# A change to a kernel

A Trainium2 kernel in raw Bass for eight cores. Each change is traced through the code before it is run; then its result is given, and at the end why.

## The inputs

From the reference program:

~~~python
D_MODEL = 1024
BATCH = 8
SEQ = 2048
DEPTH = 1
DEC_BATCH = 128
DEC_SEQ = 8
PAST_LEN = 16384
PAGE_SIZE = 128
D_CONV = D_MODEL
CONV_WIDTH = 3
POOL_WINDOWS = (2, 4, 8, 16)
N_POOL_GROUPS = len(POOL_WINDOWS)
D_POOL = D_MODEL
POOL_GROUP = D_POOL // N_POOL_GROUPS
POOL_BUF = max(POOL_WINDOWS) - 1
D_FF = 4 * D_MODEL
D_IN_ALL = 3 * D_CONV + D_POOL + 2 * D_MODEL
EPS = 1e-6
kernel_name = "gated_conv_pool_hybrid_step"
def setup_inputs(seed: int = 0) -> dict:
    key = jax.random.key(seed)
    ks = jax.random.split(key, 16)
    n = jax.random.normal
    f32 = jnp.float32
    return {
        "x_prompt": n(ks[0], (BATCH, SEQ, D_MODEL), f32),
        "x_sample": n(ks[1], (DEC_BATCH, DEC_SEQ, D_MODEL), f32),
        "state_conv": n(ks[2], (DEPTH, DEC_BATCH, CONV_WIDTH - 1, D_CONV), f32),
        "state_pool": n(ks[3], (DEPTH, DEC_BATCH, POOL_BUF, D_POOL), f32),
        "g_pre_mix": 1.0 + 0.05 * n(ks[4], (DEPTH, D_MODEL), f32),
        "w_in": n(ks[5], (DEPTH, D_MODEL, D_IN_ALL), f32) * D_MODEL ** -0.5,
        "b_gate": 0.1 * n(ks[6], (DEPTH, 2 * D_MODEL), f32),
        "w_conv": n(ks[7], (DEPTH, CONV_WIDTH, D_CONV), f32) * CONV_WIDTH ** -0.5,
        "w_out_conv": n(ks[8], (DEPTH, D_CONV, D_MODEL), f32) * D_CONV ** -0.5,
        "w_pool_group": n(ks[9], (DEPTH, N_POOL_GROUPS, POOL_GROUP, POOL_GROUP), f32) * POOL_GROUP ** -0.5,
        "pool_scale": 1.0 + 0.05 * n(ks[10], (DEPTH, D_POOL), f32),
        "w_o": n(ks[11], (DEPTH, D_MODEL, D_MODEL), f32) * D_MODEL ** -0.5,
        "g_post_mix": 1.0 + 0.05 * n(ks[12], (DEPTH, D_MODEL), f32),
        "g_pre_mlp": 1.0 + 0.05 * n(ks[13], (DEPTH, D_MODEL), f32),
        "w_up": n(ks[14], (DEPTH, D_MODEL, D_FF), f32) * D_MODEL ** -0.5,
        "w_down": n(ks[15], (DEPTH, D_FF, D_MODEL), f32) * D_FF ** -0.5,
        "g_post_mlp": 1.0 + 0.05 * n(jax.random.fold_in(key, 99), (DEPTH, D_MODEL), f32),
    }
~~~

## The kernel

This version passes the check below. Parts that the changes do not touch are left out, as marked.

~~~python
import numpy as np
from contextlib import ExitStack
import concourse.bass as bass
import concourse.mybir as mybir
from concourse.bass_utils import run_bass_kernel_spmd
F32 = mybir.dt.float32
BF16 = mybir.dt.bfloat16
ALU = mybir.AluOpType
AF = mybir.ActivationFunctionType
SZ = {F32: 4, BF16: 2}
D = 1024
KC = 8
DFF = 4096
EPS = 1e-6
NCORES = 8
POOL_W = (2, 4, 8, 16)
def _prod(xs):
    r = 1
    for x in xs:
        r *= int(x)
    return r
class _Op:
    __slots__ = ("eng", "fn", "deps", "signal", "pos", "dma", "name", "sig", "wait_val")
    def __init__(self, eng, fn, name):
        self.eng = eng
        self.fn = fn
        self.deps = set()
        self.signal = True
        self.pos = None
        self.dma = None
        self.name = name
        self.sig = None
        self.wait_val = None
class Prog:
    ENG = ("pe", "act", "dve", "pool", "sp")
    def __init__(self, nc):
        self.nc = nc
        self.engs = {"pe": nc.tensor, "act": nc.scalar, "dve": nc.vector,
                     "pool": nc.gpsimd, "sp": nc.sync}
        self.streams = {e: [] for e in self.ENG}
        self.recs = {}
        self.dma_cnt = {}
        self.out_dmas = []
# ... lines 44 to 56 left out
        def rec(base, ds):
            if not ds:
                return [(base, base + esz)]
            inner = esz + sum((c - 1) * s_ for s_, c in ds[1:])
            s0, c0 = ds[0]
            if s0 >= 2 * inner and c0 <= 32:
                out = []
                for i in range(c0):
                    out += rec(base + i * s0, ds[1:])
                return out
            return [(base, base + esz + sum((c - 1) * s_ for s_, c in ds))]
# ... lines 68 to 71 left out
    def _acc(self, op, ap, is_write):
        iv = self._iv(ap)
        if iv is None:
            return
        key, ivs, p0, p1 = iv
        if key == "PS":
            ivs = sorted({(b * 2048, b * 2048 + 2048) for lo, hi in ivs for b in range(lo // 2048, (hi - 1) // 2048 + 1)})
            p0, p1 = 0, 128
        for (lo, hi) in ivs:
            self._acc1(op, key, lo, hi, p0, p1, is_write)
# ... lines 82 to 100 left out
    def add(self, eng, fn, reads=(), writes=(), signal=True, name="", dma=None):
        op = _Op(eng, fn, name)
        op.signal = signal
        op.dma = dma
        for ap in reads:
            if ap is not None and not isinstance(ap, (int, float)):
                self._acc(op, ap, False)
        for ap in writes:
            self._acc(op, ap, True)
        op.pos = len(self.streams[eng])
        self.streams[eng].append(op)
        return op
    def dma(self, q, out, in_, semkey, name="", is_output=False, deps=(), **kw):
        cnt = self.dma_cnt.get(semkey, 0) + 16
        self.dma_cnt[semkey] = cnt
        op = self.add(q, lambda e: e.dma_start(out=out, in_=in_, **kw), reads=[in_], writes=[out],
                      name=name, dma=(semkey, cnt))
        op.deps.update(deps)
        if is_output:
            self.out_dmas.append(op)
        return op
    def mm(self, out, lhsT, rhs, start, stop, signal=None, chain=False):
        sig = stop if signal is None else signal
        kw = dict(skip_group_check=True) if chain else {}
        return self.add("pe", lambda e: e.matmul(out, lhsT, rhs, start=start, stop=stop, **kw),
                        reads=[lhsT, rhs], writes=[out], signal=sig, name="mm")
    def tr(self, out, in_, ident, signal=True):
        return self.add("pe", lambda e: e.transpose(out, in_, ident), reads=[in_, ident], writes=[out],
                        signal=signal, name="tr")
    def act(self, out, in_, func, bias=None, scale=None, accum_out=None, name="act"):
        kw = {}
        if bias is not None:
            kw["bias"] = bias
        if scale is not None:
            kw["scale"] = scale
        if accum_out is not None:
            kw["accum_out"] = accum_out
        rd = [in_] + [x for x in (bias, scale) if x is not None and not isinstance(x, (int, float))]
        wr = [out] + ([accum_out] if accum_out is not None else [])
        return self.add("act", lambda e: e.activation(out, in_, func, **kw), reads=rd, writes=wr, name=name)
    def tt(self, eng, out, in0, in1, op, name="tt"):
        return self.add(eng, lambda e: e.tensor_tensor(out, in0, in1, op), reads=[in0, in1], writes=[out], name=name)
    def ts(self, eng, out, in0, s1, s2, op0, op1=None, name="ts"):
        rd = [in0] + [x for x in (s1, s2) if x is not None and not isinstance(x, (int, float))]
        if op1 is None:
            return self.add(eng, lambda e: e.tensor_scalar(out, in0, s1, s2, op0), reads=rd, writes=[out], name=name)
        return self.add(eng, lambda e: e.tensor_scalar(out, in0, s1, s2, op0, op1), reads=rd, writes=[out], name=name)
    def stt(self, eng, out, in0, scalar, in1, op0, op1, name="stt"):
        rd = [in0, in1] + ([scalar] if not isinstance(scalar, (int, float)) else [])
        return self.add(eng, lambda e: e.scalar_tensor_tensor(out, in0, scalar, in1, op0, op1),
                        reads=rd, writes=[out], name=name)
    def copy(self, eng, out, in_, name="copy"):
        if eng == "act":
            return self.act(out, in_, AF.Identity, name=name)
        return self.add(eng, lambda e: e.tensor_copy(out, in_), reads=[in_], writes=[out], name=name)
    def memset(self, eng, out, val, name="memset"):
        return self.add(eng, lambda e: e.memset(out, val), writes=[out], name=name)
    def emit(self, stack):
        nc = self.nc
        sems = {}
        for e in ("pe", "act", "dve", "pool"):
            sems[e] = stack.enter_context(nc.semaphore("s_" + e))
        for k in self.dma_cnt:
            sems[("dma", k)] = stack.enter_context(nc.semaphore("d_" + str(k)))
# ... lines 165 to 206 left out
                        ins.then_inc(sems[("dma", op.dma[0])], 16)
# ... lines 208 to 224 left out
T = 2176
NP = 2048
NT = 17
TGS = [(0, 512, "p"), (512, 512, "p"), (1024, 512, "p"), (1536, 512, "p"), (2048, 128, "s")]
HTG = [(0, 1), (2, 3, 4)]
HBASE = [0, 1024]
NSEQ = 16
O_H = 0
O_A = 34816
O_PL = O_A + 18432
O_T = O_PL + 9216
O_SPT = O_T + 24832
O_M = O_SPT + 7680
O_S = O_M + 18432
AR_BYTES = 210112
NCH = 33
O_W = 138432
LOW = 8
O_WPG = O_W + NCH * 2048
# ... lines 244 to 269 left out
def build_program():
    nc = bass.Bass("TRN2", target_bir_lowering=False)
    P = Prog(nc)
    def din(name, shape):
        return nc.dram_tensor(name, list(shape), F32, kind="ExternalInput").ap()
    def dout(name, shape):
        return nc.dram_tensor(name, list(shape), F32, kind="ExternalOutput").ap()
# ... lines 277 to 299 left out
    x1_d = nc.dram_tensor("x1_d", [NT, 128, D], F32, kind="Internal").ap()
    def xsrc(i):
        return x_p[i * 128:(i + 1) * 128, :] if i < 16 else x_s[:, :]
    def ydst(i):
        return y_p[i * 128:(i + 1) * 128, :] if i < 16 else y_s[:, :]
    stack = ExitStack()
    with stack:
        sb = lambda name, shape, dt: stack.enter_context(nc.sbuf_tensor(name, shape, dt))
        AR = sb("AR", [128, AR_BYTES // 2], BF16)
        IDB = sb("IDB", [128, 128], BF16)
        CS = sb("CS", [128, 72], F32)
        STT_ = sb("STAT", [128, 64], F32)
        ZO = sb("ZO", [128, KC, 2], F32)
        UO = sb("UO", [128, KC, 15], F32)
        SCT = sb("SCT", [128, KC, 32], F32)
        FAC = sb("FAC", [128, 5, 16], F32)
        PS = stack.enter_context(nc.psum_tensor("PS", [128, 8, 512], F32))
        def arv(off, dt, shape):
            return _view(AR, off, dt, shape)
        HH = [arv(O_H, BF16, [KC, 1024]), arv(O_H + 16384, BF16, [KC, 1152])]
        WPG = arv(O_WPG, BF16, [4, 2, 256])
        def hk(k, a, b):
            hf = 0 if a < 1024 else 1
            return HH[hf][:, k, a - HBASE[hf]:b - HBASE[hf]]
        def h_tile(i):
            hf = 0 if i < 8 else 1
            l = i * 128 - HBASE[hf]
            return HH[hf][:, :, l:l + 128]
# ... lines 328 to 331 left out
        def cs(col, n=1):
            return CS[:, col:col + n]
        stat_ctr = [0]
        def stat():
            i = stat_ctr[0] % 63
            stat_ctr[0] += 1
            return STT_[:, i:i + 1]
        clock = [0]
        bank_used = [0] * 8
        def touch(b):
            clock[0] += 1
            bank_used[b] = clock[0]
        def bank():
            b = min((i for i in range(8) if i not in held), key=lambda i: bank_used[i])
            touch(b)
            return b
        held = set()
        def grab():
            b = bank()
            held.add(b)
            return b
        def drop(b):
            held.discard(b)
            touch(b)
        def bank2():
            b = min(range(0, 8, 2), key=lambda i: max(bank_used[i], bank_used[i + 1]))
            touch(b)
            touch(b + 1)
            return b
        def pair(b):
            return bass.AP(PS, b * 512, [[4096, 128], [1, D]])
        ctr = {}
        def rot(key, n):
            i = ctr.get(key, 0) % n
            ctr[key] = ctr.get(key, 0) + 1
            return i
        def rstd_from(ss):
            P.act(ss, ss, AF.Sqrt, bias=cs(C_EPS), scale=1.0 / D, name="sqrt")
            P.add("dve", lambda e: e.reciprocal(ss, ss), reads=[ss], writes=[ss], name="rstd")
            return ss
        def bcast(v):
            return bass.AP(v.tensor, 0, [[0, 128], [1, D]])
        steps = []
        loads = {}
        def step(w, fn):
            steps.append({"w": w, "f": fn})
        XSB = [O_M + i * 4096 for i in range(11)] + [O_M + i * 4096 for i in (5, 6, 7)] + \
              [O_M + i * 4096 for i in (11, 12, 13)]
        XS = [arv(b_, F32, [D]) for b_ in XSB]
        XSN = [arv(b_, BF16, [D]) for b_ in XSB]
        GM = arv(O_PL, F32, [D])
        Z = [arv(O_T + i * 4112, F32, [1028]) for i in range(2)]
        ZX = arv(O_SPT, F32, [1028])
        ZSX = [arv(O_T + 8224 + i * 640, F32, [16, 10]) for i in range(2)]
        XV = [arv(O_T + 9504 + i * 2048, F32, [512]) for i in range(2)]
        TCV = [arv(O_T + 13600 + i * 2048, F32, [512]) for i in range(2)]
        XN = [arv(O_T + 17696 + i * 2048, BF16, [D]) for i in range(3)]
        UC = [arv(O_T + i * 2112, F32, [527]) for i in range(3)]
        S1 = [arv(O_T + 6336 + i * 2048, F32, [512]) for i in range(2)]
        S2 = [arv(O_T + 10432 + i * 2048, F32, [512]) for i in range(2)]
        USX = [arv(O_T + 14528 + i * 1472, F32, [16, 23]) for i in range(2)]
        TMPC = arv(O_T + 17472, F32, [16])
        PB = arv(O_T + 17536, F32, [527])
        QB = arv(O_T + 19648, F32, [527])
        PSX = arv(O_T + 21760, F32, [16, 23])
        QSX = arv(O_T + 23232, F32, [16, 23])
        SPT = arv(O_SPT, F32, [KC, 240])
        o = O_S + 5376
        XR_, MT_, HN_ = [], [], []
        XR_.append([arv(o + i * 4096, F32, [D]) for i in range(3)])
        MT_.append([o + 12288, O_S])
        HN_.append([arv(o + 24576 + i * 2048, BF16, [D]) for i in range(5)])
        GPM = arv(o + 16384, F32, [D])
        GPL = arv(o + 20480, F32, [D])
        XR_.append([arv(b_, F32, [D]) for b_ in (143360, 147456, 76992, 81088, 85184, 55296)])
        MT_.append([68800, O_S])
        HN_.append([arv(b_, BF16, [D]) for b_ in (89280, 91328, 72896, 74944)])
        assert o + 24576 + 5 * 2048 <= O_W + LOW * 2048
        def chunk(key, c):
            base = O_W + (W.window[key] + c) * 2048
            return arv(base, BF16, [KC, 128])
        def block(key):
            return arv(O_W + W.window[key] * 2048, BF16, [KC, 512])
        P.dma("act", CS[:, 0:64], consts, "const")
        xload = {}
        def load_x(i, deps=()):
            xload[i] = P.dma("sp", XS[i], xsrc(i), "x%d" % (i % 11), name="xload", deps=deps)
        IDF = arv(O_T + 9504, F32, [128])
        P.memset("pool", IDF, 0.0)
        P.add("pool", lambda e: e.affine_select(out=IDF, in_=IDF, compare_op=ALU.not_equal, fill=1.0, base=0,
                                                pattern=[[-1, 128]], channel_multiplier=1),
              reads=[IDF], writes=[IDF], name="ident")
        P.add("pool", lambda e: e.iota(FAC[:, 4, :], pattern=[[1, 16]], base=1, channel_multiplier=0,
                                       allow_small_or_imprecise_dtypes=True),
              writes=[FAC[:, 4, :]], name="iota")
# ... lines 427 to 429 left out
        def late_setup():
            for g, w in enumerate(POOL_W):
                P.ts("dve", FAC[:, g, :], FAC[:, 4, :], float(w), None, ALU.min)
                P.add("dve", lambda e, g=g: e.reciprocal(FAC[:, g, :], FAC[:, g, :]),
                      reads=[FAC[:, g, :]], writes=[FAC[:, g, :]], name="recip")
                P.ts("dve", FAC[:, g, :], FAC[:, g, :], float(w), None, ALU.mult)
                P.ts("dve", cs(C_PS + 2 * g, 2), cs(C_PS + 2 * g, 2), 1.0 / w, None, ALU.mult)
            P.dma("sp", SCT[:, :, :], st_conv, "stc", name="stload")
        def to_hT(src, i, gcol):
            b = bank()
            pb = PS[:, b, :].bitcast(BF16)
            for k in range(KC):
                P.tr(pb[:, k * 128:(k + 1) * 128], src[:, k * 128:(k + 1) * 128], IDB[:, :], signal=(k == KC - 1))
            gb = bass.AP(CS, gcol, [[72, 128], [1, KC], [0, 128]])
            P.tt("dve", h_tile(i), pb.rearrange("p (k t) -> p k t", t=128), gb, ALU.mult,
                 name="evacT")
            touch(b)
        def x_norm(i, eng="dve"):
            x = XS[i]
            ss = stat()
            P.act(XN[i % 3], x, AF.Square, accum_out=ss, name="sq")
            rstd_from(ss)
            if i < 8:
                P.ts(eng, XN[i % 3], x, ss, None, ALU.mult, name="xn")
            else:
                P.stt("dve", XSN[i], x, ss, GM, ALU.mult, ALU.mult, name="xn")
        def xpose(src, i, key):
            cnt = P.dma_cnt[key] = P.dma_cnt.get(key, 0) + 16
            dst = h_tile(i)
            P.add("sp", lambda e: e.dma_start_transpose(out=dst, in_=src), reads=[src], writes=[dst], name="xpose",
                  dma=(key, cnt))
        def x_tr(i):
            to_hT(XN[i % 3], i, C_GM)
# ... lines 463 to 469 left out
        def a_keys(h, j):
            return [("a", h, j, c) for c in range(3)] if h == 0 else [("a", h, j)]
        def a_mm(j, tg, banks, cols=None, cset=(0, 1, 2)):
            h = 0 if tg < 2 else 1
            c0, n, kind = TGS[tg]
            lo, hi = cols or (0, n)
            for c in cset:
                wt = chunk(("a", 0, j, c), 0) if h == 0 else chunk(("a", h, j), c)
                for k in range(KC):
                    P.mm(PS[:, banks[c], lo:hi], wt[:, k, :], hk(k, c0 + lo, c0 + hi), start=(k == 0), stop=(k == KC - 1))
        def a_ew(j, tg, banks):
# ... lines 481 to 511 left out
            elif tg in (1, 3):
                P.copy("act", ZO[:, j, :], zb[:, 1024:1026])
        def a_unit(j, tg, pre=(), post=()):
            def f():
                for fn in pre:
                    fn()
                banks = (bank(), bank(), bank())
                a_mm(j, tg, banks)
                a_ew(j, tg, banks)
                for fn in post:
                    fn()
            step(a_keys(0 if tg < 2 else 1, j), f)
        def warm(n):
            b = bank()
            wide = bass.AP(IDB, 0, [[128, 128], [0, 4], [1, 128]])
            for i in range(n):
                P.mm(PS[:, b, :].rearrange("p (a t) -> p a t", t=128), IDB[:, :], wide, start=True, stop=True,
                     signal=(i == n - 1))
# ... lines 530 to 550 left out
        def head2():
            bk = (bank(), bank(), bank())
            a_mm(1, 0, bk)
            x_norm(4, "pool")
            a_ew(1, 0, bk)
            x_norm(5, "pool")
        step(a_keys(0, 1), head2)
        def head3():
            bk = (bank(), bank(), bank())
            a_mm(2, 0, bk)
            x_tr(4)
            x_tr(5)
            x_norm(6, "pool")
            a_ew(2, 0, bk)
            x_norm(7, "pool")
        step(a_keys(0, 2), head3)
        def head4():
            bk = [(bank(), bank(), bank()) for _ in range(2)]
            for s in range(4):
                for j in range(2):
                    a_mm(j, 1, bk[j], (s * 128, s * 128 + 128))
                if s < 2:
                    x_tr(6 + s)
            for j in range(2):
                a_ew(j, 1, bk[j])
# ... lines 576 to 579 left out
        for n_ in range(9):
            x_at[n_] = (8 + n_,)
        for n_, (j, tg) in enumerate(order):
# ... lines 583 to 596 left out
        def u_unit(j, tg):
# ... lines 598 to 627 left out
            E = 15 + nn
# ... lines 629 to 655 left out
        def m_unit(m, tg):
# ... lines 657 to 669 left out
            si = rot("sg", 2)
            s1, s2 = S1[si][:, 0:n], S2[si][:, 0:n]
            P.act(s1, PS[:, b1, 0:n], AF.Sigmoid, bias=cs(C_BG + m), name="sig1")
            P.act(s2, PS[:, b2, 0:n], AF.Sigmoid, bias=cs(C_BG + 8 + m), name="sig2")
            P.tt("dve", s1, PS[:, bA, 0:n], s1, ALU.mult, name="mA")
            P.stt("dve", s2, PS[:, bB, 0:n], cs(C_PS + m), s2, ALU.mult, ALU.mult, name="mB")
            P.tt("dve", mgT[:, m, l0:l0 + n], s1, s2, ALU.add, name="merge")
            for b in (b1, b2, bA, bB):
                touch(b)
# ... lines 679 to 687 left out
                        def f(m=m, tg=tg, g=g, mm_=mm_):
                            m_unit(m, tg)
                            if g < 3:
                                u_unit(2 * g + 2 + mm_, tg)
                        step([("m", h, m)] + ([("u", h, g + 1)] if g < 3 else []), f)
        for nh in range(2):
            loads[("o", nh)] = dict(n=4, at=LOW + 4 * nh)
        O_KEYS = [("o", 0), ("o", 1)]
        def s_buf(i):
            v = 0 if i < 8 else 1
            return (XR_[v][i % 3 if i < 8 else (i - 8) % 6], arv(MT_[v][i % 2], F32, [D]), arv(MT_[v][i % 2], BF16, [D]),
                    HN_[v][i % len(HN_[v])])
        def load_xr(i):
            P.dma("sp", s_buf(i)[0], xsrc(i), "xr%d" % (i % 6), name="xreload")
        s_bank = {}
        x1_store = {}
        def s_mm(i):
            l = i * 128 - HBASE[0 if i < 8 else 1]
            b2 = bank2()
            for nh in range(2):
                wo = block(("o", nh))
                for k in range(KC):
                    P.mm(PS[:, b2 + nh, :], mgT[:, k, l:l + 128], wo[:, k, :], start=(k == 0), stop=(k == KC - 1))
            s_bank[i] = b2
        def s_b1(i):
            b2 = s_bank.pop(i)
            pm = pair(b2)
            ss = stat()
            xr, mt, mtj, hn = s_buf(i)
            P.act(mtj, pm, AF.Square, accum_out=ss, name="sq_mix")
            rstd_from(ss)
            P.stt("dve", mt, pm, ss, GPM, ALU.mult, ALU.mult, name="mixn")
            touch(b2)
            touch(b2 + 1)
            P.tt("pool", xr, mt, xr, ALU.add, name="x1")
        def s_b2(i):
            x1, mt, mtj, hn = s_buf(i)
            x1_store[i] = P.dma("sp", x1_d[i, :, :], x1, "x1s%d" % (i % 6), name="x1store")
            ss = stat()
            P.act(hn, x1, AF.Square, accum_out=ss, name="sq_x1")
            rstd_from(ss)
            P.stt("dve", hn, x1, ss, GPL, ALU.mult, ALU.mult, name="hn")
            nx = i + 3 if i < 8 else i + 6
            if (i < 8 and nx < 8) or (i >= 8 and nx < NT):
                load_xr(nx)
            xpose(hn, i, "ts%d" % (i % 6))
        def after(s_, fn):
            f = steps[s_]["f"]
            steps[s_]["f"] = lambda: (f(), fn())
        n0 = len(steps)
        phase_b(0)
        def b0_vectors():
            P.dma("sp", GPM, bcast(g_post_mix), "gpm")
            P.dma("sp", GPL, bcast(g_pre_mlp), "gpl")
            for i in range(3):
                load_xr(i)
        f0 = steps[n0]["f"]
        steps[n0]["f"] = lambda: (P.dma("sp", SPT[:, :, :], st_pool, "stp", name="stload"), f0())
        for i in range(8, NT):
            after(n0 + i - 7, lambda i=i: xpose(XSN[i], i, "tx%d" % (i % 9)))
        after(n0 + 12, b0_vectors)
        for j in range(8):
            for n_, tg in enumerate(HTG[1]):
                pre, post, w = [], [], a_keys(1, j)
                if n_ == 0:
                    post = [lambda j=j: s_mm(j)]
                    post += [lambda j=j: s_b1(j)]
                    w = w + O_KEYS
                elif n_ == 1:
                    post = [lambda j=j: s_b2(j)]
                a_unit(j, tg, pre, post)
                steps[-1]["w"] = w
        n1 = len(steps)
        phase_b(1)
        n_b = len(steps)
        def b_tail():
            b_last()
            for t in range(8, 13):
                load_xr(t)
        after(n_b - 7, b_tail)
        def b_last():
            P.dma("sp", ncp, ZO[:, :, :], "so0", is_output=True)
            P.dma("sp", npp, UO[:, :, :], "so1", is_output=True)
            P.dma("sp", ncs, SCT[:, :, :], "so2", is_output=True)
            P.dma("sp", nps, SPT[:, :, :], "so3", is_output=True)
        HT = [list(range(0, 8)), list(range(8, 16))]
        SMP = 16
        mlp_loads = {}
        def at_step(s, fn):
            mlp_loads.setdefault(s, []).append(fn)
        O_Y = 100352
        W0, W1, W2, W3 = (144576 + i * 16384 for i in range(4))
        LAY = [
            dict(ts=118784, u=[100352 + i * 2048 for i in range(9)],
                 raw=[171200 + i * 6144 for i in range(3)], a22=[189632 + i * 2048 for i in range(4)],
                 ws=[[197824 + e * 6144 + i * 2048 for i in range(3)] for e in range(2)], s1=None,
                 b=[W0, W2, W1, W3], t1=[116736 + i * 4096 for i in range(4)],
                 cr2=[133120 + i * 2048 for i in range(4)], cl2=[67584 + i * 2048 for i in range(4)]),
            dict(ts=O_Y, u=[W1 + i * 2048 for i in range(8)] + [189632],
                 raw=[W3, W3 + 6144, W0], a22=[W3 + 12288, W3 + 14336, W0 + 6144, W0 + 8192],
                 ws=[[W2 + e * 6144 + i * 2048 for i in range(3)] for e in range(2)], s1=[W0 + 10240, 191680],
                 b=[116736, W1, W3, W2], t1=[W0 + i * 4096 for i in range(4)],
                 cr2=[16384 + i * 2048 for i in range(4)], cl2=[24576 + i * 2048 for i in range(4)]),
        ]
        GPO = arv(0, F32, [D])
        XLB = dict(enumerate((4096, 8192, 12288, 43008, 47104, 75776, 79872, 38912,
                              8192, 43008, 47104, 75776, 79872, 34816, 38912, 67584, 4096)))
        SMT = arv(12288, F32, [D])
        SA = arv(133120, BF16, [32, 128])
        JUNK = arv(141312, BF16, [D])
        hf2 = [slice(0, 512), slice(512, 1024)]
        def act_at(u, q, n=1):
            v = arv(O_A + (u // 8) * 32768 + q * 8192 + (u % 8) * 1024, BF16, [n * 512])
            return v
        def hq(half, q):
            return HH[half][:, 4 * (q // 2):4 * (q // 2) + 4, (q % 2) * 512:(q % 2) * 512 + 512]
        def ts_at(half, i):
            return arv(LAY[half]["ts"] + i * 4096, BF16, [4, 512])
        T_1, T_2, T_3, T_4 = range(4)
        def h_sums(half, which=range(4)):
            t1, t2, t3, t4 = (ts_at(half, i) for i in range(4))
            for o_, a_, b_ in [((t1, hq(half, 1), hq(half, 0)), (t2, hq(half, 3), t1),
                                (t3, hq(half, 3), hq(half, 1)), (t4, hq(half, 2), t2))[i] for i in which]:
                P.tt("dve", o_, a_, b_, ALU.subtract, name="hs")
        for n_, d_ in enumerate((6, 5, 3, 2)):
            after(n_b - d_, lambda n_=n_: h_sums(0, [n_]))
        def up_raw(half, b, i):
            L = LAY[half]
            off = L["raw"][b % 3] + i * 2048 if i < 3 else L["a22"][b % 4]
            return arv(off, BF16, [8, 128])
        def up_s(half, b, i):
            L = LAY[half]
            if i == 1:
                return up_raw(half, b, 2) if L["s1"] is None else arv(L["s1"][b % 2], BF16, [8, 128])
            return arv(L["ws"][b % 2][{2: 0, 3: 1, 4: 2}[i]], BF16, [8, 128])
        def load_up(half, b):
            L = LAY[half]
            P.dma("pool", arv(L["raw"][b % 3], BF16, [3072]), w_up3[b], "ur%d" % (b % 3), name="wload")
            P.dma("pool", arv(L["a22"][b % 4], BF16, [1024]), w_up1[b], "ua%d" % (b % 4), name="wload")
        def up_sums(half, b):
            a11, a12, a21, a22 = (up_raw(half, b, i) for i in range(4))
            s1, s2, s3, s4 = (up_s(half, b, i) for i in (1, 2, 3, 4))
            P.tt("dve", s3, a11, a21, ALU.subtract, name="ws")
            P.tt("dve", s1, a21, a22, ALU.add, name="ws")
            P.tt("dve", s2, s1, a11, ALU.subtract, name="ws")
            P.tt("dve", s4, a12, s2, ALU.subtract, name="ws")
        def up_mm(half, b, e, bk, wt, src, start):
            for k in range(4):
                P.mm(PS[:, bk, :], wt[:, 4 * e + k, :], src[:, k, :], start=(start and k == 0),
                     stop=(k == 3), chain=True)
        ub = {}
        def ubuf(half, kind, b, e):
            u = 2 * b + e
            base, n = {"p": (0, 2), "q": (2, 3), "c": (5, 2), "t": (7, 2)}[kind]
            return arv(LAY[half]["u"][base + u % n], F32, [512])
        def relu_sq(eng, dst, x):
            if eng == "act":
                P.act(x, x, AF.Relu, name="relu")
                P.act(dst, x, AF.Square, name="rsq")
            else:
                P.stt(eng, dst, x, 0.0, x, ALU.max, ALU.mult, name="rsq")
        def up_old(half, b, part):
            for e in range(2):
                u = 2 * b + e
                bb = ub[(half, "b", u)]
                if part == 6:
                    up_mm(half, b, e, bb, up_s(half, b, 2), ts_at(half, T_2), False)
                elif part == 7:
                    up_mm(half, b, e, bb, up_s(half, b, 3), ts_at(half, T_3), False)
                else:
                    up_mm(half, b, e, bb, up_raw(half, b, 3), ts_at(half, T_4), False)
            for e in range(2):
                u = 2 * b + e
                bb = ub[(half, "b", u)]
                if part == 6:
                    c = ubuf(half, "c", b, e)
                    P.tt("dve", c, PS[:, bb, :], c, ALU.add, name="C12")
                elif part == 7:
                    q = ubuf(half, "q", b, e)
                    P.tt("dve", q, PS[:, bb, :], q, ALU.add, name="C22")
                else:
                    P.act(ubuf(half, "t", b, e), PS[:, bb, :], AF.Relu, name="C21")
                    drop(bb)
        def up_fin(half, b, part):
            for e in range(2):
                u = 2 * b + e
                if part == 6:
                    relu_sq("act", act_at(u, 2), ubuf(half, "c", b, e))
                elif part == 7:
                    relu_sq("dve", act_at(u, 3), ubuf(half, "q", b, e))
                elif part == 4:
                    t = ubuf(half, "t", b, e)
                    P.tt("pool", act_at(u, 1), t, t, ALU.mult, name="sq21")
                else:
                    relu_sq("dve", act_at(u, 0), ubuf(half, "p", b, e))
        def up_new(half, b, part):
            for e in range(2):
                u = 2 * b + e
                if part == 1:
                    bk = ub[(half, "b", u)] = grab()
                    up_mm(half, b, e, bk, up_raw(half, b, 0), hq(half, 0), True)
                elif part == 5:
                    bk = ub[(half, "c", u)] = grab()
                    up_mm(half, b, e, bk, up_s(half, b, 1), ts_at(half, T_1), True)
                elif part == 2:
                    bk = ub[(half, "a", u)] = grab()
                    up_mm(half, b, e, bk, up_raw(half, b, 1), hq(half, 2), True)
                else:
                    up_mm(half, b, e, ub[(half, "c", u)], up_s(half, b, 4), hq(half, 3), False)
            for e in range(2):
                u = 2 * b + e
                if part == 1:
                    P.copy("act", ubuf(half, "p", b, e), PS[:, ub[(half, "b", u)], :], name="p1")
                elif part == 5:
                    P.copy("act", ubuf(half, "q", b, e), PS[:, ub[(half, "c", u)], :], name="p5")
                elif part == 2:
                    p = ubuf(half, "p", b, e)
                    bk = ub[(half, "a", u)]
                    P.tt("dve", p, PS[:, bk, :], p, ALU.add, name="C11")
                    drop(bk)
                else:
                    bk = ub[(half, "c", u)]
                    P.copy("act", ubuf(half, "c", b, e), PS[:, bk, :], name="p53")
                    drop(bk)
        def up_sample(b):
# ... lines 913 to 921 left out
            touch(bk)
            P.tt("pool", SA[:, 4 * b:4 * b + 4, :], t.rearrange("p (a c) -> p a c", c=128),
                 t.rearrange("p (a c) -> p a c", c=128), ALU.mult, name="sq_s")
        def up_step(half, p, extra=(), mid=()):
            mid = list(mid)
            o, n = (p - 1 if p > 0 else None), (p if p < 8 else None)
            fill = list(extra)
            if o is not None:
                up_old(half, o, 6)
            if n is not None:
                up_new(half, n, 1)
            elif fill:
                fill.pop(0)()
            if mid:
                mid.pop(0)()
            if o is not None:
                up_fin(half, o, 6)
                up_old(half, o, 7)
                up_fin(half, o, 7)
            if n is not None:
                up_new(half, n, 5)
            elif fill:
                fill.pop(0)()
            if mid:
                mid.pop(0)()
            if o is not None:
                up_old(half, o, 4)
                up_fin(half, o, 4)
            if n is not None:
                if n + 1 < 8:
                    up_sums(half, n + 1)
                up_new(half, n, 2)
                up_fin(half, n, 2)
                up_new(half, n, 3)
                if half == 1:
                    up_sample(n)
            for fn in fill:
                fn()
        dn = {}
        def bq(half, q, u, n=1):
            return arv(LAY[half]["b"][q] + u * 1024, BF16, [n * 512])
        def y_at(u, n=1):
            return arv(O_Y + u * 1024, BF16, [n * 512])
        def load_dn(half, q, pieces=range(4)):
            for pc in pieces:
                P.dma("pool", bq(half, q, 4 * pc, 4), w_dn[q, pc], "dn%d_%d" % (q, pc), name="wload")
        def xl_at(i):
            return arv(XLB[i], F32, [D])
        def load_xl(*ts):
            for i in ts:
                P.dma("sp", xl_at(i), x1_d[i, :, :], "xl%d" % (i % 8 if i < 16 else 8), name="x1load", deps=[x1_store[i]])
        def d_mm(bk, lhs, i, rhs, us, start, stop, sig):
            for u in us:
                P.mm(PS[:, bk, :], lhs(u)[:, i * 128:(i + 1) * 128], rhs(u), start=(start and u == us[0]),
                     stop=(stop and u == us[-1]), signal=(sig and u == us[-1]), chain=True)
        A_ = [lambda u, q=q: act_at(u, q) for q in range(4)]
        def d_smp(half, bk, odd, q, pc, start, stop):
            us = range(4 * pc, 4 * pc + 4)
            for u in us:
                P.mm(PS[:, bk, :], SA[:, 2 * u + odd, :], bq(half, q, u), start=(start and u == us[0]),
                     stop=(stop and u == us[-1]), signal=(u == us[-1]))
        def d_p1(half, pc):
            if pc == 0:
                dn["b"] = [grab() for _ in range(4)]
                if half == 1:
                    dn["sl"] = grab()
            us = range(4 * pc, 4 * pc + 4)
            for i in range(4):
                d_mm(dn["b"][i], A_[0], i, lambda u: bq(half, 0, u), us, pc == 0, pc == 3, pc == 3 or i == 3)
            if half == 1:
                d_smp(half, dn["sl"], 0, 0, pc, pc == 0, False)
            if pc == 3:
                for i in range(4):
                    P.copy("act", t1v(half, i, 0), PS[:, dn["b"][i], :], name="p1")
        def t1v(half, i, side=None):
            off = LAY[half]["t1"][i]
            return arv(off, F32, [D]) if side is None else arv(off + side * 2048, F32, [512])
        def a_sum(out_q, in0, in1, op):
            for g in range(2):
                P.tt("dve", out_q(8 * g, 8), in0(8 * g, 8), in1(8 * g, 8), op, name="as")
        def aq(q):
            return lambda u, n: act_at(u, q, n)
        def b_sum(half, out, in0, in1, op, pieces=range(4)):
            for pc in pieces:
                P.tt("dve", bq(half, out, 4 * pc, 4), bq(half, in0, 4 * pc, 4), bq(half, in1, 4 * pc, 4), op, name="bs")
        def out_tile(half, i, x, xl, ydst_):
            ss = stat()
            P.act(JUNK, x, AF.Square, accum_out=ss, name="sq_mlp")
            rstd_from(ss)
            P.stt("dve", x, x, ss, GPO, ALU.mult, ALU.mult, name="mlpn")
            P.tt("pool", x, x, xl, ALU.add, name="y")
            P.dma("sp", ydst_, x, "y%d" % (i % 4), name="ystore", is_output=True)
        def d0(half):
            a_sum(lambda u, n: y_at(u, n), aq(2), aq(3), ALU.add)
            a_sum(aq(2), aq(0), aq(2), ALU.subtract)
            if half == 0:
                P.dma("sp", GPO, bcast(g_post_mlp), "gpo")
            load_xl(*((0, 1, 2) if half == 0 else (SMP, 8)))
# ... lines 1020 to 1039 left out
        def cr2v(half, i):
            return arv(LAY[half]["cr2"][i], F32, [512])
        def cl2v(half, i):
            return arv(LAY[half]["cl2"][i], F32, [512])
# ... lines 1044 to 1057 left out
        def d3(half):
            b_sum(half, 1, 3, 1, ALU.subtract) if half == 0 else None
            n = 4 if half == 0 else 3
            if half == 0:
                b_sum(half, 0, 3, 0, ALU.subtract)
                b_sum(half, 2, 2, 0, ALU.subtract)
            for pc in range(4):
                us = range(4 * pc, 4 * pc + 4)
                if half == 1:
                    d_smp(half, dn["sr"], 1, 3, pc, False, pc == 3)
                    if pc == 3:
                        P.copy("act", SMT[:, hf2[1]], PS[:, dn["sr"], :], name="sr")
                        drop(dn["sr"])
                for i in range(n):
                    d_mm(dn["c"][i], A_[1], i, lambda u: bq(half, 3, u), us, False, pc == 3, pc == 3)
            for i in range(n):
                P.copy("act", t1v(half, i, 1), PS[:, dn["c"][i], :], name="p53")
                drop(dn["c"][i])
            if half == 1:
                k5, k3 = grab(), grab()
                d_mm(k5, y_at, 3, lambda u: bq(half, 0, u), range(16), True, True, True)
                d_mm(k3, A_[1], 3, lambda u: bq(half, 3, u), range(16), True, True, True)
                P.copy("act", cr2v(half, 3), PS[:, k5, :], name="p5")
                b_sum(half, 0, 3, 0, ALU.subtract)
                x = t1v(half, 3, 1)
                P.tt("dve", x, PS[:, k3, :], cr2v(half, 3), ALU.add, name="p53")
                drop(k5)
                drop(k3)
                b_sum(half, 1, 3, 1, ALU.subtract)
                b_sum(half, 2, 2, 0, ALU.subtract)
                out_tile(half, 0, SMT, xl_at(SMP), ydst(SMP))
        def d4(half):
            load_xl(*((3, 4, 5, 6) if half == 0 else (9, 10, 11, 12)))
            for pc in range(4):
                us = range(4 * pc, 4 * pc + 4)
                for i in range(4):
                    d_mm(dn["b"][i], A_[0], i, lambda u: bq(half, 0, u), us, False, pc == 3, pc == 3)
            for i in range(4):
                x = t1v(half, i, 1)
                P.tt("dve", x, PS[:, dn["b"][i], :], x, ALU.add, name="C12")
            if half == 0:
                h_sums(1)
        def d5(half):
            tl = HT[half]
            load_xl(*((7,) if half == 0 else (13, 14, 15)))
            for i in range(4):
                d_mm(dn["b"][i], A_[2], i, lambda u: bq(half, 1, u), range(16), False, True, True)
                t = tl[i]
                out_tile(half, i, t1v(half, i), xl_at(t), ydst(t))
                x = cr2v(half, i)
                P.tt("dve", x, PS[:, dn["b"][i], :], x, ALU.add, name="C22")
                s0 = dn[("s0", i)] = stat()
                P.act(JUNK[:, hf2[0]], x, AF.Square, accum_out=s0, name="sq_r")
                P.ts("dve", s0, s0, 1.0 / D, EPS, ALU.mult, ALU.add, name="s0e")
                P.tt("dve", x, x, GPO[:, hf2[1]], ALU.mult, name="gp1")
            if half == 0:
                up_sums(1, 0)
        def d6(half):
            tl = HT[half]
            for i in range(4):
                bk = dn["b"][i]
                d_mm(bk, A_[3], i, lambda u: bq(half, 2, u), range(16), False, True, True)
                t = tl[4 + i]
                xl = xl_at(t)
                s0, s1 = dn[("s0", i)], stat()
                xs = [cl2v(half, i), cr2v(half, i)]
                P.act(JUNK[:, hf2[0]], PS[:, bk, :], AF.Square, accum_out=s1, name="sq_l")
                P.act(s1, s1, AF.Sqrt, bias=s0, scale=1.0 / D, name="sqrt_l")
                P.tt("dve", xs[0], PS[:, bk, :], GPO[:, hf2[0]], ALU.mult, name="gp0")
                drop(bk)
                P.add("dve", lambda e, s1=s1: e.reciprocal(s1, s1), reads=[s1], writes=[s1], name="rstd")
                for hh, q in ((0, "sp"), (1, "act" if t == HT[1][-1] else "sp")):
                    P.stt("dve", xs[hh], xs[hh], s1, xl[:, hf2[hh]], ALU.mult, ALU.add, name="yl")
                    P.dma(q, ydst(t)[:, hf2[hh]], xs[hh], "yl%d_%d" % (hh, i), name="ystore", is_output=True)
        tiles2 = list(range(8, NT))
        for n_, i in enumerate(tiles2):
            def fn(n_=n_, i=i):
                if n_ == 0:
                    load_xr(13)
                s_mm(i)
                s_b1(i)
                if n_ > 1:
                    s_b2(i - 2)
                if n_ == 6:
                    up_sums(0, 0)
            step(O_KEYS, fn)
        at_step(n_b - 2, lambda: load_up(0, 0))
        at_step(n_b + 1, lambda: load_up(0, 1))
        for half in range(2):
            for p in range(9):
                def fn(half=half, p=p):
                    if p == 8:
                        up_step(half, p, [lambda pc=pc: d_p1(half, pc) for pc in range(4)],
                                [lambda: None, lambda: load_dn(1, 1, (0, 1, 2))] if half == 1 else ())
                    elif half == 0 and p == 0:
                        up_step(half, p, mid=[lambda: s_b2(NT - 2), lambda: s_b2(NT - 1)])
                    else:
                        up_step(half, p)
                s_ = len(steps)
                step([], fn)
                if p + 2 < 8 and (half == 0 or p + 2 >= 2):
                    at_step(s_, lambda half=half, p=p: load_up(half, p + 2))
                if half == 0:
                    if p == 4:
                        at_step(s_, lambda: load_dn(0, 0))
# ... lines 1163 to 1168 left out
                else:
                    if p == 4:
                        at_step(s_, lambda: load_dn(1, 0))
                    if p == 8:
                        at_step(s_, lambda: load_dn(1, 2))
            for n_, df in enumerate((d0, d1, d2, d3, d4, d5, d6)):
                def fn(df=df, half=half):
                    df(half)
                s_ = len(steps)
                step([], fn)
                if n_ == 0:
                    if half == 0:
                        at_step(s_, lambda: load_dn(0, 3))
                    else:
                        at_step(s_, lambda: (load_dn(1, 1, (3,)), load_dn(1, 3)))
                if n_ == 4 and half == 0:
                    at_step(s_, lambda: load_up(1, 0))
                    at_step(s_, lambda: load_up(1, 1))
        W = Weights(steps, loads)
# ... lines 1188 to 1200 left out
        def issue(key, deps=()):
            n, c = loads[key]["n"], W.window[key]
            src = srcs[key]
            dst = arv(O_W + c * 2048, BF16, [n, 1024]) if len(src.shape) == 3 else arv(O_W + c * 2048, BF16, [n * 1024])
            wl[key] = P.dma("pool", dst, src, "w%d_%d" % (c, n), name="wload", deps=deps)
# ... lines 1206 to 1208 left out
        def flush(n):
            for key in pending[:n]:
                issue(key)
                if key == ("a", 0, 2, 2):
                    for i in range(4, 8):
                        load_x(i, [wl[("a", 0, 1, 1)]] if i == 4 else ())
                    P.dma("sp", GM, bcast(g_pre_mix), "gm")
            del pending[:n]
# ... lines 1217 to 1237 left out
_NC_CACHE = {}
def kernel(**inputs):
# ... lines 1240 to 1247 left out
    xv_, b_, c_, u_, gc_, gp_ = (cols(s) for s in range(6))
# ... lines 1249 to 1279 left out
    R = res.results
# ... lines 1281 to 1289 left out
~~~

## The check

Each version is built for the chip and then run in the instruction-level simulator with its race detector on. The run must end, and the outputs must be finite and agree with the reference within bounds. A version can fail by a data race, a semaphore race, a deadlock, NaN or inf, wrong values, a read of memory that it has not written, or a refusal by the build. The simulator fills memory that was never written with NaN and refuses most reads of bytes that still belong to an earlier tile. The race detector takes semaphore waits and drains, with what follows from them, as order. Queue order serves between TensorE's matmuls and transposes, except in the row-tile case below; on another engine it does not order a compute instruction's write after an earlier compute instruction's read, whatever the distance. It also counts as data races, when nothing orders them, two engines on one PSUM bank and 32-partition quadrant, reads included; two matmuls from different row tiles of one tiling mode into one bank and quadrant; and two Pool instructions in which different Q7 cores both read or both write the same 16 partitions, the cores being counted from each operand's start partition. A wait on an engine's compute instruction covers its earlier compute instructions. Most reads of SBUF or PSUM bytes last written under another tensor's name are refused, padding included.

## Change 1, to the kernel above

~~~diff
--- before.py
+++ after.py
@@ -403,7 +403,8 @@
         HN_.append([arv(o + 24576 + i * 2048, BF16, [D]) for i in range(5)])
         GPM = arv(o + 16384, F32, [D])
         GPL = arv(o + 20480, F32, [D])
-        XR_.append([arv(b_, F32, [D]) for b_ in (143360, 147456, 76992, 81088, 85184, 55296)])
+        XR_.append([arv(b_, F32, [D]) for b_ in (143360, 147456, 76992, 63488, 85184, 55296,
+                                                   38912, 47104, 81088)])
         MT_.append([68800, O_S])
         HN_.append([arv(b_, BF16, [D]) for b_ in (89280, 91328, 72896, 74944)])
         assert o + 24576 + 5 * 2048 <= O_W + LOW * 2048
@@ -695,10 +696,10 @@
         O_KEYS = [("o", 0), ("o", 1)]
         def s_buf(i):
             v = 0 if i < 8 else 1
-            return (XR_[v][i % 3 if i < 8 else (i - 8) % 6], arv(MT_[v][i % 2], F32, [D]), arv(MT_[v][i % 2], BF16, [D]),
+            return (XR_[v][i % 3 if i < 8 else i - 8], arv(MT_[v][i % 2], F32, [D]), arv(MT_[v][i % 2], BF16, [D]),
                     HN_[v][i % len(HN_[v])])
         def load_xr(i):
-            P.dma("sp", s_buf(i)[0], xsrc(i), "xr%d" % (i % 6), name="xreload")
+            P.dma("sp", s_buf(i)[0], xsrc(i), "xr%d" % (i % 9), name="xreload")
         s_bank = {}
         x1_store = {}
         def s_mm(i):
@@ -709,6 +710,8 @@
                 for k in range(KC):
                     P.mm(PS[:, b2 + nh, :], mgT[:, k, l:l + 128], wo[:, k, :], start=(k == 0), stop=(k == KC - 1))
             s_bank[i] = b2
+        def store_x1(i):
+            x1_store[i] = P.dma("sp", x1_d[i, :, :], s_buf(i)[0], "x1s%d" % (i % 6), name="x1store")
         def s_b1(i):
             b2 = s_bank.pop(i)
             pm = pair(b2)
@@ -719,17 +722,19 @@
             P.stt("dve", mt, pm, ss, GPM, ALU.mult, ALU.mult, name="mixn")
             touch(b2)
             touch(b2 + 1)
-            P.tt("pool", xr, mt, xr, ALU.add, name="x1")
+            P.tt("pool" if i < 8 else "dve", xr, mt, xr, ALU.add, name="x1")
+            if i >= 8:
+                store_x1(i)
         def s_b2(i):
             x1, mt, mtj, hn = s_buf(i)
-            x1_store[i] = P.dma("sp", x1_d[i, :, :], x1, "x1s%d" % (i % 6), name="x1store")
+            if i < 8:
+                store_x1(i)
             ss = stat()
             P.act(hn, x1, AF.Square, accum_out=ss, name="sq_x1")
             rstd_from(ss)
             P.stt("dve", hn, x1, ss, GPL, ALU.mult, ALU.mult, name="hn")
-            nx = i + 3 if i < 8 else i + 6
-            if (i < 8 and nx < 8) or (i >= 8 and nx < NT):
-                load_xr(nx)
+            if i + 3 < 8:
+                load_xr(i + 3)
             xpose(hn, i, "ts%d" % (i % 6))
         def after(s_, fn):
             f = steps[s_]["f"]
@@ -749,12 +754,12 @@
         for j in range(8):
             for n_, tg in enumerate(HTG[1]):
                 pre, post, w = [], [], a_keys(1, j)
-                if n_ == 0:
+                if n_ == 0 and j > 0:
+                    post = [lambda j=j: s_b2(j - 1)]
+                elif n_ == 1:
                     post = [lambda j=j: s_mm(j)]
                     post += [lambda j=j: s_b1(j)]
                     w = w + O_KEYS
-                elif n_ == 1:
-                    post = [lambda j=j: s_b2(j)]
                 a_unit(j, tg, pre, post)
                 steps[-1]["w"] = w
         n1 = len(steps)
@@ -762,9 +767,10 @@
         n_b = len(steps)
         def b_tail():
             b_last()
-            for t in range(8, 13):
+            for t in (8, 9, 10, 11, 12, 16):
                 load_xr(t)
         after(n_b - 7, b_tail)
+        after(n1 + 1, lambda: s_b2(7))
         def b_last():
             P.dma("sp", ncp, ZO[:, :, :], "so0", is_output=True)
             P.dma("sp", npp, UO[:, :, :], "so1", is_output=True)
@@ -948,7 +954,7 @@
                 up_old(half, o, 4)
                 up_fin(half, o, 4)
             if n is not None:
-                if n + 1 < 8:
+                if n < 7:
                     up_sums(half, n + 1)
                 up_new(half, n, 2)
                 up_fin(half, n, 2)
@@ -1088,30 +1094,40 @@
                 out_tile(half, 0, SMT, xl_at(SMP), ydst(SMP))
         def d4(half):
             load_xl(*((3, 4, 5, 6) if half == 0 else (9, 10, 11, 12)))
-            for pc in range(4):
-                us = range(4 * pc, 4 * pc + 4)
-                for i in range(4):
-                    d_mm(dn["b"][i], A_[0], i, lambda u: bq(half, 0, u), us, False, pc == 3, pc == 3)
-            for i in range(4):
-                x = t1v(half, i, 1)
-                P.tt("dve", x, PS[:, dn["b"][i], :], x, ALU.add, name="C12")
             if half == 0:
                 h_sums(1)
+            for pr in (0, 2):
+                for pc in range(4):
+                    us = range(4 * pc, 4 * pc + 4)
+                    for i in (pr, pr + 1):
+                        d_mm(dn["b"][i], A_[0], i, lambda u: bq(half, 0, u), us, False, pc == 3, pc == 3)
+                for i in (pr, pr + 1):
+                    x = t1v(half, i, 1)
+                    P.tt("dve", x, PS[:, dn["b"][i], :], x, ALU.add, name="C12")
+                if half == 0 and pr == 0:
+                    for i in (0, 1):
+                        out_right(half, i)
+        def out_right(half, i):
+            t = HT[half][i]
+            out_tile(half, i, t1v(half, i), xl_at(t), ydst(t))
         def d5(half):
             tl = HT[half]
             load_xl(*((7,) if half == 0 else (13, 14, 15)))
+            if half == 0:
+                for i in (2, 3):
+                    out_right(half, i)
             for i in range(4):
                 d_mm(dn["b"][i], A_[2], i, lambda u: bq(half, 1, u), range(16), False, True, True)
-                t = tl[i]
-                out_tile(half, i, t1v(half, i), xl_at(t), ydst(t))
+                if half == 1:
+                    out_right(half, i)
                 x = cr2v(half, i)
                 P.tt("dve", x, PS[:, dn["b"][i], :], x, ALU.add, name="C22")
                 s0 = dn[("s0", i)] = stat()
                 P.act(JUNK[:, hf2[0]], x, AF.Square, accum_out=s0, name="sq_r")
                 P.ts("dve", s0, s0, 1.0 / D, EPS, ALU.mult, ALU.add, name="s0e")
                 P.tt("dve", x, x, GPO[:, hf2[1]], ALU.mult, name="gp1")
-            if half == 0:
-                up_sums(1, 0)
+                if half == 0 and i == 1:
+                    up_sums(1, 0)
         def d6(half):
             tl = HT[half]
             for i in range(4):
@@ -1133,13 +1149,14 @@
         for n_, i in enumerate(tiles2):
             def fn(n_=n_, i=i):
                 if n_ == 0:
-                    load_xr(13)
+                    for t in (13, 14, 15):
+                        load_xr(t)
                 s_mm(i)
                 s_b1(i)
-                if n_ > 1:
-                    s_b2(i - 2)
-                if n_ == 6:
+                if n_ == 0:
                     up_sums(0, 0)
+                if n_ in (4, 6, 8):
+                    s_b2({4: 8, 6: 9, 8: 14}[n_])
             step(O_KEYS, fn)
         at_step(n_b - 2, lambda: load_up(0, 0))
         at_step(n_b + 1, lambda: load_up(0, 1))
@@ -1149,8 +1166,8 @@
                     if p == 8:
                         up_step(half, p, [lambda pc=pc: d_p1(half, pc) for pc in range(4)],
                                 [lambda: None, lambda: load_dn(1, 1, (0, 1, 2))] if half == 1 else ())
-                    elif half == 0 and p == 0:
-                        up_step(half, p, mid=[lambda: s_b2(NT - 2), lambda: s_b2(NT - 1)])
+                    elif half == 0 and 0 < p < 7:
+                        up_step(half, p, mid=[lambda p=p: s_b2((11, 13, 15, 12, 10, 16)[p - 1])])
                     else:
                         up_step(half, p)
                 s_ = len(steps)
~~~

### Trace

1. Hunks in diff order.
 - `XR_[1]`: nine fp32 buffers for tiles 8 to 16. Tile 11 goes to 63488, 14 to 38912, 15 to 47104, 16 to 81088.
 - `s_buf` and `load_xr`: index `i - 8`, key `xr(i % 9)`.
 - `store_x1`: the store moves into `s_b1` for i >= 8, and the `x1` add moves to DVE there. `s_b2` no longer reloads tiles from 14 up.
 - Phase A for half 1: `s_mm`/`s_b1` move to n_ == 1 and `s_b2(j - 1)` to n_ == 0 of the next j. `s_b2(7)` follows step n1 + 1.
 - `b_tail` loads 8 to 12 and 16; the first tile step loads 13 to 15.
 - `if n < 7` replaces `n + 1 < 8`.
 - `d4`/`d5`: `h_sums(1)` goes first, matmuls go in pairs, `out_right` moves, and `up_sums(1, 0)` moves inside the d5 loop after i == 1.
 - Tile steps: `s_b2` for 8, 9, 14 at n_ 4, 6, 8; `up_sums(0, 0)` at n_ 0. The others go to up steps p = 1 to 6 as `(11, 13, 15, 12, 10, 16)[p - 1]`.

2. Address base. O_A = 34816, O_PL = 53248, O_T = 62464, O_SPT = 87296, O_M = 94976, O_S = 113408, o = 118784.
 The x1 ranges (4096 bytes each) are 8: 143360, 9: 147456, 10: 76992, 11: 63488, 12: 85184, 13: 55296, 14: 38912, 15: 47104, 16: 81088.
 They are disjoint from one another, from MT (68800 to 72896; 113408 to 117504) and from HN (72896 to 76992; 89280 to 93376).

3. Phase A reorder. For j = 0, n_ 0 now has no post and n_ 1 runs `s_mm(0)`, `s_b1(0)`. For j = 1, n_ 0 runs `s_b2(0)`. `s_b2(7)` runs after step n1 + 1. Every tile 0 to 7 has `s_b1` before `s_b2`.
 Reload: `s_b2(4)` loads tile 7 into slot 1, which tile 4 used; its last readers precede it and `_acc` records them. Closed.

4. The x1 add on DVE takes two SBUF operands of partitions 0 to 127, fp32, which is legal. The store follows it in `s_b1`, and `s_buf(i)[0]` is the same view. `load_xl` still finds `x1_store[i]` set.
 `n < 7` equals `n + 1 < 8`. `up_sums(0, 0)` at n_ 0 reads loads issued by `at_step(n_b - 2)`, before it, and writes 197824 upward, clear of the x1 ranges.

5. Semaphore keys. Does any key now have two DMAs in flight? Tiles 8 and 14 both use `ts2`. The HN slots are 0 and 2, so tile 14's `hn` waits on no reader of tile 8's. ACT's write of `hn` for tile 12 (slot 0, p = 4) then needs the transpose of tile 8.
 The Trainium skill's page on DMA warns that two in-flight DMAs on one semaphore can satisfy the earlier wait falsely. `dma` and `xpose` add no dependency on the previous op of the key; whether `emit` does is in the omitted lines. This stays a possible fault, not an established one.

6. Deferred `s_b2` against the activations. `act_at(u, q)` is `O_A + (u // 8) * 32768 + q * 8192 + (u % 8) * 1024`, 1024 bytes per u. In step p, the first `mid` runs before any `up_fin` of that step. Writes finished by then are q1, q2, q3 for blocks up to p - 2 and q0 for blocks up to p - 1.
 - p = 1, tile 11, 63488 to 67584: q3 of u 4 to 7, first written at p = 3. Intact.
 - p = 2, tile 13, 55296: q2 of u 4 to 7, first written at p = 3. Intact.
 - p = 3, tile 15, 47104: q1 of u 4 to 7, written late in p = 3, after `mid`. Intact.
 - Tile 14, 38912: q0 of u 4, written at p = 2, while its `s_b2` is at n_ 8. Intact.
 - p = 4, tile 12, 85184: q2 of u 9 spans 84992 to 86016, written at p = 5. Intact.
 - p = 5, tile 10, 76992: q1 of u 9 spans 76800 to 77824, written by the late part 4 of p = 5. Intact.
 - p = 6, tile 16, 81088 to 85184: q2 of u 8 is 34816 + 32768 + 16384 = 83968, to 84992, and u 9 starts at 84992. Block 4 holds u 8 and u 9.

7. Following tile 16. At p = 5, o = 4, `up_fin(half, o, 6)` runs `relu_sq("act", act_at(u, 2), ...)` for u 8 and 9. That writes bytes 83968 to 86016, covering columns 720 to 1023 of tile 16's fp32 x1.
 `s_b2(16)` runs at p = 6. Its `P.act(hn, x1, AF.Square, accum_out=ss)` and the following `P.stt("dve", hn, x1, ss, GPL, ...)` read pairs of bf16 squared activations as fp32. No reload from `x1_d` lies between.
 Dependencies order the write after the old readers (the store included) and the new read after the write, so no SBUF race is raised there. All views are of tensor AR and the bytes are written, so no read is refused. The bits are non-negative finite bf16 pairs, hence finite floats.
 `hn` for the sample tile is wrong in about 30 % of its columns, and `ss` is wrong for all of them. `up_sample` lies partly in left-out lines, but the transpose puts this `hn` in `h_tile(16)`, the sample rows of HH[1].

8. `d4` and `d5` for half 0. `h_sums(1)` writes 100352 to 116736, the y area; the printed `d4` matmuls read `A_[0]` and `bq(0, 0)`, not y. `out_right` for 0 and 1 comes after their C12 adds; `xl_at` 0 to 2 are loaded in `d0` and 3 in `d4`. Those hold.

9. `up_sums(1, 0)` after i == 1. Does it touch live d5 data? W2 = 144576 + 32768 = 177344. `LAY[1]["ws"]` starts at W2, so s2, s3 and s4 of block 0 go to 177344 to 183488. `LAY[0]["b"] = [W0, W2, W1, W3]`, so `bq(0, 1, u)` is W2 + 1024u.
 In d5, `d_mm(dn["b"][i], A_[2], i, lambda u: bq(half, 1, u), range(16), ...)` reads u 0 to 15 for each i. Trips 0 and 1 read the sums `b_sum` built. After trip 1, u 0 to 5 hold up-projection sums, and trips 2 and 3 multiply by them.
 Previously `up_sums` came after trip 3. The recorded dependencies place the write after trips 0 and 1 and before 2 and 3, so the order is fixed and the values wrong. The banks of i = 2 and 3 carry this into C22 and then `d6`, that is, tiles 2 and 3 in `cr2v` and tiles 6 and 7 in `cl2v`, which go to `ydst`.

10. Weighing. Steps 7 and 9 each give a finite corruption on every schedule, reaching the sample and prompt outputs well beyond rounding. The shared key of step 5 could be reported earlier if the omitted `emit` does nothing for it, but the printed lines do not decide that. The forecast is wrong values, with the d5 overwrite of W2 the plainest cause.

Verdict before the run: it gives wrong values (chance of passing: 3 in 100).

### Result

The version failed with a semaphore race.

~~~text
SemaphoreRace: DVE (I-8958) waits for semaphore $195 d_ts4 >= 32, which can be met by SP (I-10276) (incremented it to 32) and also by SP (I-10278) (incremented it to 48): on hardware the wait may pass after either.
~~~

## Trying a fix

The message concerns two transposes on `d_ts4`. Its keys are `i % 6`, so tiles 4, 10 and 16 bring it to 16, 32 and 48. Once tile 10 is transposed, DVE's `rsq` of u 13 (bytes 72704 to 73728) must wait for 32 before overwriting `hn` at 72896. The new `s_b2` order issues 10, then 16, from different `HN_` slots, so nothing orders the second after the first. Step 5 suspected this for `ts2`. `x1s2` to `x1s4` have the same slip: the nine `XR_` buffers removed the reload that waited for the earlier store. Each tile from 8 needs its own key; `tx` and `xr` already have one, ordered by `h_tile(i)` and the x1 add. Steps 7 and 9 also hold: tile 16 must run by p = 5, and `up_sums(1, 0)` after trip 3.

~~~diff
--- before.py
+++ after.py
@@ -712,5 +712,6 @@
             s_bank[i] = b2
         def store_x1(i):
-            x1_store[i] = P.dma("sp", x1_d[i, :, :], s_buf(i)[0], "x1s%d" % (i % 6), name="x1store")
+            key = "x1s%d" % (i % 6) if i < 8 else "xr%d" % (i % 9)
+            x1_store[i] = P.dma("sp", x1_d[i, :, :], s_buf(i)[0], key, name="x1store")
         def s_b1(i):
             b2 = s_bank.pop(i)
@@ -736,5 +737,5 @@
             if i + 3 < 8:
                 load_xr(i + 3)
-            xpose(hn, i, "ts%d" % (i % 6))
+            xpose(hn, i, "ts%d" % (i % 6) if i < 8 else "tx%d" % (i % 9))
         def after(s_, fn):
             f = steps[s_]["f"]
@@ -1127,5 +1128,5 @@
                 P.ts("dve", s0, s0, 1.0 / D, EPS, ALU.mult, ALU.add, name="s0e")
                 P.tt("dve", x, x, GPO[:, hf2[1]], ALU.mult, name="gp1")
-                if half == 0 and i == 1:
+                if half == 0 and i == 3:
                     up_sums(1, 0)
         def d6(half):
@@ -1167,6 +1168,6 @@
                         up_step(half, p, [lambda pc=pc: d_p1(half, pc) for pc in range(4)],
                                 [lambda: None, lambda: load_dn(1, 1, (0, 1, 2))] if half == 1 else ())
-                    elif half == 0 and 0 < p < 7:
-                        up_step(half, p, mid=[lambda p=p: s_b2((11, 13, 15, 12, 10, 16)[p - 1])])
+                    elif half == 0 and p < 6:
+                        up_step(half, p, mid=[lambda p=p: s_b2((11, 13, 15, 12, 10, 16)[p])])
                     else:
                         up_step(half, p)
~~~

Each tile's second transpose follows the readers of its first, and each x1 store follows the add that waited for its load, so both reused keys stay ordered with no new semaphore. At p = 5 tile 16 is read before u 8 and 9 overwrite it, and `bq(0, 1)` stays whole through all four trips of `d5`. The remaining risk is another unordered key or left-out code that touches the moved buffers. A pass is likely. Chance of passing: 82 in 100.

The patched version passed the check.

The run confirms that the patched version passes; it was not run on a chip. The own keys cure the race. Not every tile from 8 needed one, though: tiles 9 and 15 shared `ts3` safely, since tile 13's `hn` reuses slot 1 and so waits for tile 9's transpose before tile 15's is issued. No run tested a hunk alone, and that `x1s2` to `x1s4` raced is unproven: ACT's writes at p = 5 already need tile 16's store before Pool overwrites tile 10. That `rsq` is the waiting op is likely. Step 9 errs on tiles 2 and 3. Given up: the early `up_sums(1, 0)`.

## Why change 1 failed

The Trainium skill's DMA page gives the rule: with two DMAs in flight on one semaphore, an intermediate count does not tell whose data landed. In the first kernel tile 14 reused slot 2 between tiles 10 and 16, and its Square waited for tile 10's transpose. On a chip, SP completions are not FIFO, so increments of the later transpose could fill the count early.

The trace in hindsight. Step 5 had the right mechanism but tested only tiles 8 and 14 on `ts2`, then left it as merely possible; step 10 ranked it below wrong values. Listing every `i % 6` class against the new order would have shown 4, 10, 16. Checking `HN_[v][i % len(HN_[v])]` would have shown that tile 14, now early, no longer separates 10 from 16. The printed `xpose` adds no edge to the key's previous DMA. The 8 and 14 pair looks unordered too, but the message does not name it; the patched version separates it as well.

Step 7's arithmetic stands: tile 16's x1 loses columns 720 to 1023 at p = 5. The patched version runs `s_b2(16)` in the first `mid` of p = 5, before that write. Step 9's overwrite of `W2` also stands, and the patched version runs `up_sums(1, 0)` only after trip 3. No run showed either fault.

Step 9's tile list is wrong: `d6` sends both `cl2v` and `cr2v` to `tl[4 + i]`, so only tiles 6 and 7 suffer. Step 4 missed a write: with `s1=None`, `up_s(0, 0, 1)` is `up_raw(0, 0, 2)`, so `up_sums(0, 0)` also writes 175296 to 177344, not only from 197824 upward. That too is clear of the x1 ranges, so the step's conclusion holds.

To carry over. When a change reorders DMAs whose semaphore keys rotate, list every key's users in the new issue order and find, for each neighbouring pair whose earlier count something waits for, the wait that finishes one before the next is issued. A buffer reuse that once supplied that wait may have moved.
